# A change to a kernel

A Trainium2 kernel in Tile for eight cores. Each change is traced through the code before it is run; then its result is given, and at the end why.

## The inputs

From the reference program:

~~~python
D_MODEL = 1024
BATCH = 1
SEQ = 256
DEPTH = 2
CHUNK = 64
D_FF = 2816
MIX_W = 256
N_BRANCH = 4
S5_GROUPS = 16
S5_GROUP_CH = MIX_W // S5_GROUPS
S5_STATE = 64
POOL_WINDOWS = (2, 4, 8, 16)
POOL_GROUP_CH = MIX_W // len(POOL_WINDOWS)
RW_HEAD = 64
RW_HEADS = MIX_W // RW_HEAD
RW_W_RANK = 64
RW_A_RANK = 64
RW_G_RANK = 128
RW_GN_EPS = 64e-5
CONV_W = 3
NORM_EPS = 1e-6
SPLIT_POINTS = tuple(MIX_W * i for i in range(1, 9))
IN_WIDTH = 8 * MIX_W + N_BRANCH * D_MODEL
kernel_name = 'hybrid_gated_s5_pool_rwkv7_shortconv_macaron'
~~~

The reference program's inputs, by name, type and shape, before any split over the cores:

~~~text
x: bfloat16 [1, 256, 1024]
ffn1_norm: bfloat16 [2, 1024]
ffn1_w_gate: bfloat16 [2, 1024, 2816]
ffn1_w_up: bfloat16 [2, 1024, 2816]
ffn1_w_down: bfloat16 [2, 2816, 1024]
mix_norm: bfloat16 [2, 1024]
w_in: bfloat16 [2, 1024, 6144]
s5_lambda_re: bfloat16 [2, 16, 64]
s5_lambda_im: bfloat16 [2, 16, 64]
s5_log_dt: bfloat16 [2, 16]
s5_b_re: bfloat16 [2, 16, 64, 16]
s5_b_im: bfloat16 [2, 16, 64, 16]
s5_c_re: bfloat16 [2, 16, 16, 64]
s5_c_im: bfloat16 [2, 16, 16, 64]
s5_d: bfloat16 [2, 256]
s5_w_glu: bfloat16 [2, 256, 256]
pool_w: bfloat16 [2, 4, 64, 64]
pool_scale: bfloat16 [2, 256]
rwkv_mu_rkv: bfloat16 [2, 3, 256]
rwkv_mu_wag: bfloat16 [2, 3, 1024]
rwkv_w0: bfloat16 [2, 256]
rwkv_w1: bfloat16 [2, 1024, 64]
rwkv_w2: bfloat16 [2, 64, 256]
rwkv_a0: bfloat16 [2, 256]
rwkv_a1: bfloat16 [2, 1024, 64]
rwkv_a2: bfloat16 [2, 64, 256]
rwkv_g1: bfloat16 [2, 1024, 128]
rwkv_g2: bfloat16 [2, 128, 256]
rwkv_k_k: bfloat16 [2, 256]
rwkv_k_a: bfloat16 [2, 256]
rwkv_r_k: bfloat16 [2, 4, 64]
rwkv_ln_w: bfloat16 [2, 256]
rwkv_ln_b: bfloat16 [2, 256]
conv_w: bfloat16 [2, 3, 256]
w_branch: bfloat16 [2, 4, 256, 1024]
w_out: bfloat16 [2, 1024, 1024]
ffn2_norm: bfloat16 [2, 1024]
ffn2_w_gate: bfloat16 [2, 1024, 2816]
ffn2_w_up: bfloat16 [2, 1024, 2816]
ffn2_w_down: bfloat16 [2, 2816, 1024]
final_norm: bfloat16 [1024]
~~~

## The kernel

This version passes the check below. Parts that the changes do not touch are left out, as marked.

~~~python
import math
import numpy as np
import ml_dtypes
import concourse.bass as bass
from concourse import mybir
BF = mybir.dt.bfloat16
F32 = mybir.dt.float32
ACT = mybir.ActivationFunctionType
ALU = mybir.AluOpType
MULT, ADD, SUB, MAX = ALU.mult, ALU.add, ALU.subtract, ALU.max
D, S, F, L = 1024, 256, 2816, 2
FC = F // 8
KAPPA = 0.5 * math.exp(-0.5)
BIG = 2.0 ** 40
LNBIG = 40.0 * math.log(2.0)
MAGIC = 1.5 * 2.0 ** 23
def input_shard_spec():
    c8 = ("core_a", "core_b", "hbm")
    return {
        "ffn1_w_gate": (None, None, c8), "ffn1_w_up": (None, None, c8), "ffn1_w_down": (None, c8, None),
        "ffn2_w_gate": (None, None, c8), "ffn2_w_up": (None, None, c8), "ffn2_w_down": (None, c8, None),
        "x": (None, c8, None),
# ... lines 23 to 29 left out
def _const_tables():
# ... lines 31 to 46 left out
    MA = [strict, incl, incl]
    cols = [ident, iota, strict, m8t, m8n, l128n] + lv + MA
    ct = np.concatenate(cols, 1).astype(ml_dtypes.bfloat16)
    pw = np.zeros((4, 256, 256), np.float32)
    ss = np.arange(256)[:, None]
    tt = np.arange(256)[None, :]
    for g, w in enumerate((2, 4, 8, 16)):
        pw[g] = ((ss <= tt) & (ss > tt - w)) / np.minimum(tt + 1, w) - (ss == tt)
    return ct, pw.astype(ml_dtypes.bfloat16)
def kernel(tc, ins, outs):
    nc = tc.nc
    out = outs[0]
    G = [list(range(8))]
    pin = [False]
    class Ordered:
        def __init__(self, eng):
            self.eng = eng
        def __getattr__(self, name):
            f = getattr(self.eng, name)
            if not callable(f):
                return f
            def call(*a, **k):
                r = f(*a, **k)
                if pin[0] and hasattr(r, "ins"):
                    tc.keep_in_program_order(r)
                return r
            return call
    V, A, P = Ordered(nc.vector), Ordered(nc.scalar), Ordered(nc.gpsimd)
    class T:
        @staticmethod
        def matmul(*a, **k):
            return tc.keep_in_program_order(nc.tensor.matmul(*a, **k))
        @staticmethod
        def transpose(*a, **k):
            return tc.keep_in_program_order(nc.tensor.transpose(*a, **k))
# ... lines 82 to 88 left out
    oth0 = head * 64 + (1 - half) * 32
    from contextlib import ExitStack
    with ExitStack() as es:
        cp = es.enter_context(tc.sbuf_pool(name="consts", bufs=1))
        wp = es.enter_context(tc.sbuf_pool(name="wts", bufs=2))
        mp = es.enter_context(tc.sbuf_pool(name="mixw", bufs=1))
        xp = es.enter_context(tc.sbuf_pool(name="xch", bufs=1))
        kp = es.enter_context(tc.sbuf_pool(name="work", bufs=1))
        pp = es.enter_context(tc.psum_pool(name="pp", bufs=4))
        pq_ = es.enter_context(tc.psum_pool(name="pq", bufs=3))
        pw_ = es.enter_context(tc.psum_pool(name="pw", bufs=1))
        def ps(shape=(128, 512), dt=F32, name="ps"):
            return pp.tile(list(shape), dt, tag="ps", name=name)
        def psb(shape=(128, 512), dt=F32, name="psb"):
            return pq_.tile(list(shape), dt, tag="psb", name=name)
        wps = pw_.tile([128, 512], F32, tag="psw", name="wps")
        def wt(shape, dt, name):
            return kp.tile(list(shape), dt, tag=ALIAS.get(name, name), name=name)
        ALIAS = {f"sn{j}": f"sm{j}" for j in range(4)}
        ALIAS.update(ph="sm0", rd="sm1", mt0="lp", th="th", zz="zz")
        rbuf = [xp.tile([128, 2, 8, 128], BF, name=f"rbuf{i}") for i in range(2)]
        hbuf = [xp.tile([128, 8, 256], BF, name=f"hbuf{i}") for i in range(2)]
        ybuf = [[xp.tile([128, 2, 256], BF, name=f"yb{l}_{g}") for g in range(4)] for l in range(L)]
        xr = cp.tile([32, 1024], BF, name="xr")
        nc.sync.dma_start(out=xr[:], in_=ins["x"][0])
        ct = cp.tile([128, ct_np.shape[1] - 384], BF, name="ct")
        idt = cp.tile([128, 384], BF, name="idt")
        nc.scalar.dma_start(out=idt[:], in_=ct_d[:, 0:384])
        o = [0]
        def col(n):
            o[0] += n
            return ct[:, o[0] - n:o[0]]
# ... lines 121 to 126 left out
        MA = col(384).rearrange("p (a t) -> p a t", a=3)
        gr_ = cp.tile([56, 128], BF, name="gr_")
# ... lines 129 to 131 left out
        mur = cp.tile([48, 128], BF, name="mur")
        SHARED = ("gw", "la", "lb", "stk", "rkv", "glu", "s5z", "s5b")
        def src8(src, n=8):
            return src.to_broadcast([1, n])
        def hold(dst, src):
            P.tensor_copy(dst, src)
        def load_mix_a(l, src):
            w = s5w[l]
            def mt(shape, dt, name):
                tag = name if name in SHARED else f"{name}{l}"
                return mp.tile(list(shape), dt, tag=tag, name=f"{name}{l}")
            win = ins["w_in"][l].rearrange("(k p) c -> p k c", p=128)
            rkv = mt([128, 8, 256], BF, "rkv")
            raw = mp.tile([128, 8, 256], BF, tag="lraw", name="lraw")
# ... lines 146 to 162 left out
            def prep_lora():
                for j, (a, b) in enumerate(((0, 64), (64, 128), (128, 256))):
                    P.tensor_tensor(lb[:, :, a:b], raw[:, :, a:b], muf[:, l, j, :].unsqueeze(2).to_broadcast([128, 8, b - a]), MULT)
                V.tensor_tensor(la[:], raw[:], lb[:], SUB)
# ... lines 167 to 176 left out
            def prep_pv():
                V.tensor_copy(pv[0:64, 0:8], pvb[:, :, l])
                V.tensor_scalar(pv[0:64, 8:10], pv[0:64, 0:2], 0.5, None, MULT)
                V.tensor_scalar(pv[0:64, 10:11], pv[0:64, 3:4], -0.5, 1.0, MULT, ADD)
                V.tensor_scalar(pv[0:64, 11:12], pv[0:64, 3:4], 0.5, None, MULT)
                V.tensor_scalar(pv[0:64, 12:15], pv[0:64, 5:8], -1.0, 1.0, MULT, ADD)
                V.tensor_copy(pv[64:128, 0:15], pv[0:64, 0:15])
                V.tensor_scalar(brk[:], blk2[:], pv[:, 4:5], None, MULT)
# ... lines 185 to 191 left out
        def load_mix_b(l, src):
            w = s5w[l]
            def mt(shape, dt, name):
                tag = name if name in SHARED else f"{name}{l}"
                return mp.tile(list(shape), dt, tag=tag, name=f"{name}{l}")
# ... lines 197 to 202 left out
            def prep_sv():
                V.tensor_copy(svf[:], svb[:, :, l])
                for j in range(3):
                    V.tensor_scalar(cd[:, j, :], ident[0:32, 0:32], svf[:, 2 + j:3 + j], None, MULT)
# ... lines 207 to 223 left out
            def prep_glu():
                for q in range(2):
                    for j in range(2):
                        P.tensor_copy(glp[:, q, j, :].rearrange("p (r i) -> p r i", r=8),
                                      glu[:, q, :].rearrange("p (r j i) -> p j r i", r=8, j=2)[:, j])
# ... lines 229 to 234 left out
        def load_s5(l, w):
            def mt(shape, dt, name):
                return mp.tile(list(shape), dt, tag=f"{name}{l}", name=f"{name}{l}")
            f = mt([128, 24], F32, "s5f")
            def c(k):
                return f[:, k:k + 1]
            def prep_a():
                V.tensor_copy(f[:, 0:3], s5p[:, :, l])
                A.activation(c(3), c(2), ACT.Exp)
                V.tensor_tensor(c(4), c(0), c(3), MULT)
                A.activation(c(5), c(4), ACT.Exp)
# ... lines 246 to 302 left out
        def load_ffn(nm, l, src=None):
            g = wp.tile([128, 8, FC], BF, tag="wg", name="wg")
            u = wp.tile([128, 8, FC], BF, tag="wu", name="wu")
            d = wp.tile([128, 3, 1024], BF, tag="wd", name="wd")
# ... lines 307 to 319 left out
        ones = cp.tile([128, 128], BF, name="ones")
        V.memset(ones[:], 1.0)
        mhalf = cp.tile([128, 2], F32, name="mhalf")
        V.memset(mhalf[:], -0.5)
        cst = cp.tile([128, 4], F32, name="cst")
# ... lines 325 to 327 left out
        dum = cp.tile([1, 2], F32, name="dum")
        o1f = cp.tile([128, 128], F32, name="o1f")
        V.memset(o1f[:], 1.0)
        shp = [cp.tile([128, 129], F32, name=f"shp{j}") for j in range(2)]
        shp2 = cp.tile([64, 257], F32, name="shp2")
# ... lines 333 to 335 left out
        cz = cp.tile([32, 258], BF, name="cz")
        V.memset(cz[:, 0:2], 0.0)
        cp2 = cp.tile([128, 129], F32, name="cp2")
        V.memset(cp2[:, 0:1], 0.0)
        blk2 = cp.tile([128, 2], BF, name="blk2")
# ... lines 341 to 343 left out
        fil = cp.tile([128, 512], BF, name="fil")
        V.memset(fil[:], 0.0)
        identf = cp.tile([128, 128], F32, name="identf")
# ... lines 347 to 349 left out
        s5p = cp.tile([128, 3, 2], BF, name="s5p")
# ... lines 351 to 354 left out
        s5b = cp.tile([128, 2, 2, 16], BF, name="s5b")
        s5c = cp.tile([32, 2, 2, 128], BF, name="s5c")
# ... lines 357 to 362 left out
        svb = cp.tile([32, 5, 2], BF, name="svb")
# ... lines 364 to 367 left out
        gnf = cp.tile([128, 56], F32, name="gnf")
        muf = cp.tile([128, 2, 3, 8], BF, name="muf")
        pvb = cp.tile([64, 8, 2], BF, name="pvb")
# ... lines 371 to 376 left out
        lnb = cp.tile([128, 2, 2, 64], BF, name="lnb")
# ... lines 378 to 381 left out
        pwt = cp.tile([128, 2, 256], BF, name="pwt")
        nc.sync.dma_start(out=pwt[:], in_=pw_d[bass.ds(head, 1), :, :].rearrange("a (b p) t -> p (a b) t", p=128))
        xt = cp.tile([128, 8, 32], F32, name="xt")
        NSEM = 1 + 6 * 3 + L * 4
        all_out = [t[:] for t in rbuf + hbuf] + [t[:] for l in range(L) for t in ybuf[l]]
        with tc.collective(replica_groups=G, shared_outs=all_out, sems=NSEM) as cc:
            si = [0]
            hi = [0]
            def nsem():
                si[0] += 1
                return cc.sems[si[0] - 1]
            def gather(dst, src):
                s = nsem()
                inc = cc.remote_dma_broadcast_einops(dst[:], src[:], remote_sem=s, repeat="R p f -> S p R f")
                cc.wait_inc(s, inc, acquire=[dst[:]])
            def warm(lhsT, n):
                for _ in range(n):
                    T.matmul(wps[:], lhsT=lhsT, rhs=fil[:], start=True, stop=True)
            def preload(func, src):
                A.activation(dum[0:1, 0:1], src, func, scale=0.0, bias=cst[0:1, 2:3])
            def norm(gi, nxt):
                sq = wt([128, 8, 32], BF, "sq")
                xg = wt([128, 8, 32], F32, "xg")
                pst = ps([128, 32], F32, "pst")
                for hh in range(2):
                    ks = slice(4 * hh, 4 * hh + 4)
                    A.activation(sq[:, ks], xt[:, ks], ACT.Square)
                    P.tensor_tensor(xg[:, ks], xt[:, ks], gnf[:, gi + 4 * hh:gi + 4 * hh + 4].unsqueeze(2).to_broadcast([128, 4, 32]), MULT)
                    for k in range(4 * hh, 4 * hh + 4):
                        T.matmul(pst[:], lhsT=ones[:], rhs=sq[:, k, :], start=(k == 0), stop=(k == 7))
                warm(sq[:, 4:8, :].rearrange("p k s -> p (k s)"), 3)
                ms = wt([128, 32], F32, "ms")
                A.activation(ms[:], pst[:], ACT.Sqrt, scale=1.0 / D, bias=cst[:, 0:1])
                rs = wt([128, 32], F32, "rs")
                V.reciprocal(rs[:], ms[:])
                if nxt is not None:
                    preload(nxt, ms[0:1, 0:1])
                hn = kp.tile([128, 8, 32], BF, tag="hn", name="hn")
                V.tensor_tensor(hn[:], xg[:], rs[:].unsqueeze(1).to_broadcast([128, 8, 32]), MULT)
                return hn
            def norm_gather(gi, nxt):
                hn = norm(gi, nxt)
                warm(hn[:, 0:4, :].rearrange("p k s -> p (k s)"), 5)
                hb = hbuf[hi[0] % 2]
                hi[0] += 1
                s = nsem()
                inc = cc.remote_dma_broadcast_einops(hb[:], hn[:].rearrange("p k s -> p (k s)"), remote_sem=s, repeat="R p f -> S p R f")
                cc.wait_inc(s, inc, acquire=[hb[:]])
                return hb
            ri = [0]
            def push_reduce(mm, scale):
# ... lines 433 to 435 left out
                for hh in range(2):
                    pt = kp.tile([128, 8, 4, 32], BF, tag=f"part{hh}", name=f"part{hh}")
# ... lines 438 to 457 left out
            def ffn(hb, wts, mid=()):
# ... lines 459 to 461 left out
                for c in range(3):
# ... lines 463 to 472 left out
                    sg = kp.tile([128, 256], F32, tag="sg", name="sg")
# ... lines 474 to 480 left out
                def mm(b):
                    if b >= 6:
                        pd = ps([128, 256], F32, f"pd{b}")
                        for c in range(2):
                            T.matmul(pd[:], lhsT=d[:, c, 128 * b:128 * b + 128], rhs=act[:, c, :], start=(c == 0), stop=False)
                    else:
                        pd = pds[b]
                    T.matmul(pd[:], lhsT=d[0:96, 2, 128 * b:128 * b + 128], rhs=act[0:96, 2, :], start=False, stop=True)
                    return pd[:]
                push_reduce(mm, 0.5)
            def proj(dst, wt_, c0, m, hb, last=True):
                for k in range(8):
                    T.matmul(dst, lhsT=wt_[:, k, c0:c0 + m], rhs=hb[:, :, 32 * k:32 * k + 32], start=(k == 0), stop=(last and k == 7))
            def proj_shift(dst, wt_, c0, m, hb):
                d3 = dst.rearrange("p (r s) -> p r s", r=8)
                for k in range(8):
                    T.matmul(d3[:, :, 1:32], lhsT=wt_[:, k, c0:c0 + m], rhs=hb[:, :, 32 * k:32 * k + 31], start=False, stop=False)
                    T.matmul(d3[:, 1:8, 0:1], lhsT=wt_[:, k, c0:c0 + m], rhs=hb[:, 0:7, 32 * k + 31:32 * k + 32], start=False, stop=(k == 7))
            def bcast_y(l, g, src):
                s = nsem()
                dst = ybuf[l][g]
                inc = cc.remote_dma_broadcast_einops(dst[:], src[:], remote_sem=s, repeat="R (j i) f -> S (R i) j f", sizes={"j": 2})
                cc.wait_inc(s, inc, acquire=[dst[:]])
            def mixer(l, hb, w):
                pv = w["pv"]
                def pc(j, p=slice(0, 128)):
                    return pv[p, j:j + 1]
                H = (slice(0, 64), slice(64, 128))
                TQ = (slice(0, 128), slice(128, 256))
                sv = {}
                pin[0] = True
                late = []
                def defer(n, fn):
                    late.append([n, fn])
                def background():
                    svf = w["svf"]
                    pst = psb([128, 256], F32, "pstk")
                    sv["pst"] = pst
                    for k in range(8):
                        T.matmul(pst[:], lhsT=w["stk"][:, k, :], rhs=hb[:, :, 32 * k:32 * k + 32], start=(k == 0), stop=(k == 7))
                        yield
                    ua = wt([32, 256], BF, "ua")
                    stks = wt([128, 256], F32, "stks")
                    sv["stks"] = stks
                    sv["e_ua"] = lambda: A.copy(ua[:], pst[0:32, :])
                    sv["e_stk"] = lambda: A.copy(stks[:], pst[:])
                    pvu = psb([128, 256], F32, "pvu")
                    for k in range(8):
                        T.matmul(pvu[:], lhsT=w["rkv"][:, k, 128:256], rhs=hb[:, :, 32 * k:32 * k + 32], start=(k == 0), stop=(k == 7))
                        yield
                    vv = wt([64, 256], BF, "vv")
                    ubs = wt([64, 256], BF, "ubs")
                    def e_pvu():
                        A.activation(shp2[:, 1:257], pvu[0:64, :], ACT.Copy, scale=pc(7, H[0]))
                        A.copy(ubs[:], pvu[64:128, :])
                        V.scalar_tensor_tensor(vv[:], pvu[0:64, :], pc(14, H[0]), shp2[:, 0:256], MULT, ADD)
                    sv["e_pvu"] = e_pvu
                    pbu = psb([128, 2, 256], F32, "pbu")
                    cs = w["cs"]
                    cos, sin = cs[:, 0, :], cs[:, 1, :]
                    m = [wt([128, 256], F32, f"sm{j}") for j in range(4)]
                    bus = wt([128, 2, 256], F32, "bus")
                    def e_bus():
                        A.copy(bus[:], pbu[:])
                        P.tensor_tensor(m[0][:], bus[:, 0, :], cos, MULT)
                        P.tensor_tensor(m[1][:], bus[:, 1, :], sin, MULT)
                        P.tensor_tensor(m[0][:], m[0][:], m[1][:], ADD)
                        P.tensor_tensor(m[2][:], bus[:, 1, :], cos, MULT)
                        P.tensor_tensor(m[3][:], bus[:, 0, :], sin, MULT)
                        P.tensor_tensor(m[2][:], m[2][:], m[3][:], SUB)
                    sv["e_bus"] = e_bus
                    gr = wt([128, 256], F32, "gr")
                    gi = wt([128, 256], F32, "gi")
                    mg = w["mag"].to_broadcast([128, 256])
                    n = [wt([128, 256], F32, f"sn{j}") for j in range(4)]
                    hr = wt([128, 256], BF, "hr")
                    him = wt([128, 256], BF, "him")
                    def s5_scan():
                        V.tensor_tensor_scan(gr[:], mg, m[0][:], 0.0, MULT, ADD)
                        V.tensor_tensor_scan(gi[:], mg, m[2][:], 0.0, MULT, ADD)
                        P.tensor_tensor(n[0][:], gr[:], cos, MULT)
                        P.tensor_tensor(n[1][:], gi[:], sin, MULT)
                        P.tensor_tensor(hr[:], n[0][:], n[1][:], SUB)
                        P.tensor_tensor(n[2][:], gi[:], cos, MULT)
                        P.tensor_tensor(n[3][:], gr[:], sin, MULT)
                        P.tensor_tensor(him[:], n[2][:], n[3][:], ADD)
                    sv["s5"] = s5_scan
                    for j in range(2):
                        T.matmul(pbu[:, j, :], lhsT=w["bt"][:, j, :], rhs=ua[:], start=True, stop=True)
                        yield
                    plg = psb([128, 256], F32, "plg")
                    d3 = plg[:].rearrange("p (r s) -> p r s", r=8)
# ... lines 573 to 580 left out
                    defer(3, lambda: A.activation(lgs[:], plg[:], ACT.Tanh, scale=0.5))
                    pvt = psb([128, 2, 64], BF, "pvt")
                    for q in range(2):
                        T.transpose(pvt[:, q, :], vv[:, TQ[q]], ident[0:64, 0:64])
                    vt = wt([128, 2, 64], BF, "vt")
                    defer(3, lambda: A.copy(vt[:], pvt[:]))
                    sv["vt"] = vt
                    yield
                    pub = psb([128, 2, 64], BF, "pub")
                    for q in range(2):
                        T.transpose(pub[:, q, :], ubs[:, TQ[q]], ident[0:64, 0:64])
                    ubt = wt([128, 2, 64], BF, "ubt")
                    defer(3, lambda: A.copy(ubt[:], pub[:]))
                    yield
                    gth = wt([128, 4, 256], F32, "gth")
                    sv["gth"] = gth
                    def gate(g):
                        pgt = psb([128, 256], F32, "pgt")
                        for k in range(8):
                            T.matmul(pgt[:], lhsT=w["gw"][:, k, 128 * g:128 * g + 128], rhs=hb[:, :, 32 * k:32 * k + 32], start=(k == 0), stop=(k == 7))
                            yield
                        defer(3, lambda: A.activation(gth[:, g, :], pgt[:], ACT.Tanh, scale=0.5))
                    yield from gate(3)
                    pg = psb([128, 2, 64], F32, "pgg")
                    for q in range(2):
                        T.matmul(pg[:, q, :], lhsT=lgs[:, TQ[q]], rhs=w["lg2"][:], start=True, stop=False)
                        T.matmul(pg[:, q, :], lhsT=ones[:], rhs=w["lg2"][:], start=False, stop=True)
                    gsb = wt([128, 2, 64], F32, "gsb")
                    defer(3, lambda: A.copy(gsb[:], pg[:]))
                    sv["gsb"] = gsb
                    yield
                    ppl = psb([64, 256], F32, "ppl")
                    for q in range(2):
                        T.matmul(ppl[:], lhsT=ubt[:, q, :], rhs=pwt[:, q, :], start=(q == 0), stop=(q == 1))
                        yield
                    pl = wt([64, 256], BF, "pl")
                    defer(3, lambda: A.copy(pl[:], ppl[:]))
                    pcv = psb([32, 256], F32, "pcv")
                    for j in range(3):
                        T.matmul(pcv[:], lhsT=w["cd"][:, j, :], rhs=cz[:, j:j + 256], start=(j == 0), stop=(j == 2))
                        yield
                    yd = wt([32, 256], BF, "yd")
                    def e_yd():
                        V.tensor_tensor(yd[:], pcv[:], stks[64:96, :], MULT)
                        bcast_y(l, 3, yd[:])
                    defer(2, e_yd)
                    pyb = psb([32, 256], F32, "pyb")
                    T.matmul(pyb[:], lhsT=w["pw"][:], rhs=pl[:], start=True, stop=True)
                    yb = wt([32, 256], BF, "ybv")
                    def e_yb():
                        A.activation(yb[:], pyb[:], ACT.Copy, scale=svf[:, 1:2])
                        bcast_y(l, 1, yb[:])
                    defer(2, e_yb)
                    yield
                    pys = psb([32, 256], F32, "pys")
                    T.matmul(pys[:], lhsT=w["ctt"][:, 0, :], rhs=hr[:], start=True, stop=False)
                    T.matmul(pys[:], lhsT=w["ctt"][:, 1, :], rhs=him[:], start=False, stop=True)
                    uf = wt([32, 256], F32, "uf")
                    A.activation(uf[:], stks[0:32, :], ACT.Copy, scale=svf[:, 0:1])
                    ys = wt([32, 256], F32, "ys")
                    yq = wt([32, 256], F32, "yq")
                    ga = wt([32, 256], BF, "ga")
                    def g1():
                        V.tensor_tensor(ys[:], pys[:], uf[:], ADD)
                        V.scalar_tensor_tensor(yq[:], ys[:], 0.044715, ys[:], MULT, MULT)
                        V.scalar_tensor_tensor(yq[:], yq[:], 1.0, ys[:], ADD, MULT)
                        A.activation(yq[:], yq[:], ACT.Tanh, scale=0.7978845608028654)
                    def g3():
                        V.scalar_tensor_tensor(ga[:], yq[:], 1.0, ys[:], ADD, MULT)
                        bcast_y(l, 0, ga[:])
                    yield
                    defer(2, g1)
                    defer(5, g3)
                    yield from gate(1)
                    yield from gate(0)
                    yield from gate(2)
                def conv_in():
                    V.tensor_tensor(cz[:, 2:258], sv["pst"][96:128, :], sv["stks"][32:64, :], MULT)
                bg = background()
                def fill(n):
                    for _ in range(n):
                        end = next(bg, "end") == "end"
                        for e in list(late):
                            e[0] -= 1
                            if e[0] <= 0:
                                late.remove(e)
                                e[1]()
                        if end and not late:
                            break
                prk = ps([128, 256], F32, "prk")
                proj(prk[:], w["rkv"], 0, 128, hb)
                plw = ps([128, 256], F32, "plw")
                proj(plw[:], w["la"], 0, 128, hb, last=False)
                proj_shift(plw[:], w["lb"], 0, 128, hb)
                def lerp(j, src, dt):
                    s_ = shp[j]
                    z = wt([128, 128], dt, f"rkvs{j}")
                    A.activation(s_[H[0], 1:129], src[:, 0:128], ACT.Copy, scale=pc(5 + j, H[0]))
                    A.activation(s_[H[1], 0:129], src[:, 127:256], ACT.Copy, scale=pc(5 + j, H[0]))
                    for q in range(2):
                        V.scalar_tensor_tensor(z[H[q], :], src[:, TQ[q]], pc(12 + j, H[0]), s_[H[q], 0:128], MULT, ADD)
                    return z
                kk_ = lerp(1, prk[64:128, :], F32)
                k2 = wt([128, 128], BF, "k2")
                A.activation(k2[:], kk_[:], ACT.Square, scale=pc(2))
                psn = ps([128, 2], F32, "psn")
                T.matmul(psn[:], lhsT=k2[:], rhs=blk2[:], start=True, stop=True)
# ... lines 688 to 692 left out
                V.tensor_copy(rb2[:], r2[:].unsqueeze(2).to_broadcast([128, 2, 64]))
                fill(8)
                lw = wt([128, 256], BF, "lw")
                A.activation(lw[0:64], plw[0:64], ACT.Tanh)
                V.tensor_copy(lw[64:128], plw[64:128])
                fill(1)
                sv["e_ua"]()
                pz = [ps([128, 128], F32, f"pz{j}") for j in range(2)]
                for j in range(2):
                    for q in range(2):
                        T.matmul(pz[j][H[q], :], lhsT=w["l2"][H[j], :], rhs=lw[H[j], TQ[q]], start=True, stop=True)
                thw = wt([128, 128], F32, "thw")
                A.activation(thw[:], pz[0][:], ACT.Tanh, scale=0.5, bias=pc(8))
                V.tensor_tensor_scan(cp2[:, 1:129], thw[:], o1f[:], 0.0, ADD, ADD)
                tha = wt([128, 128], F32, "tha")
                A.activation(tha[:], pz[1][:], ACT.Tanh, scale=0.5, bias=pc(9))
                b1 = wt([128, 128], F32, "b1")
                V.scalar_tensor_tensor(b1[:], tha[:], 1.0, kk_[:], ADD, MULT)
                pr2 = ps([128, 128], F32, "pr2b")
                T.matmul(pr2[:], lhsT=rb2[:].rearrange("p q c -> p (q c)"), rhs=identf[:], start=True, stop=True)
                bb = wt([128, 128], F32, "bbv")
                V.scalar_tensor_tensor(bb[:], b1[:], pc(2), pr2[:], MULT, MULT)
                ep = wt([128, 129], F32, "ep")
                en = wt([128, 128], F32, "en")
                A.activation(ep[:], cp2[:], ACT.Exp, scale=-KAPPA)
                A.activation(en[:], cp2[:, 1:129], ACT.Exp, scale=KAPPA, bias=cst[:, 1:2])
                AR = wt([128, 2, 128], BF, "AR")
                Bt = wt([128, 128], BF, "Bt")
                Kt = wt([128, 128], BF, "Kt")
                Bt2 = wt([128, 128], BF, "Bt2")
                Kt2 = wt([128, 128], BF, "Kt2")
                V.scalar_tensor_tensor(AR[:, 0, :], kk_[:], pc(2), ep[:, 0:128], MULT, MULT)
                V.tensor_tensor(Bt[:], bb[:], en[:], MULT)
                fill(9)
                sv["e_bus"]()
                kf = wt([128, 128], F32, "kf")
                A.activation(kf[:], tha[:], ACT.Identity, scale=pc(11), bias=pc(10))
                sv["e_stk"]()
                pN = []
                for q in range(2):
                    p_ = ps([128, 2, 128], F32, f"pN{q}")
                    T.matmul(p_[:, 0, :], lhsT=Bt[H[q]], rhs=AR[H[q], 0, :], start=True, stop=True)
                    T.matmul(p_[:, 1, :], lhsT=AR[H[q], 0, :], rhs=Bt[H[q]], start=True, stop=True)
                    pN.append(p_)
                QQ = []
                for q in range(2):
# ... lines 739 to 744 left out
                NL = []
                def lvl(i):
                    t_ = wt([128, 2, 128], BF, f"NL{i}")
                    V.tensor_tensor(t_[:], NTd[:], lvm[i].unsqueeze(1).to_broadcast([128, 2, 128]), MULT)
                    NL.append(t_)
                lvl(0)
                k32 = wt([128, 128], F32, "k32")
                P.tensor_tensor(k32[:], kk_[:], kf[:], MULT)
                P.tensor_tensor(Kt[:], k32[:], en[:], MULT)
                def ar(q):
                    return AR[H[q]].rearrange("p a t -> p (a t)")
                def ev(q, dst, src):
                    if q == 0:
                        V.tensor_copy(dst, src)
                    else:
                        A.copy(dst, src)
                N2, Yq, N4, XX = [None] * 2, [None] * 2, [None] * 2, [None] * 2
                fill(4)
                for q in range(2):
                    n, nt = QQ[q]
                    pq = ps([128, 2, 128], F32, f"pq{q}")
                    T.matmul(pq[:, 0, :], lhsT=nt, rhs=n, start=True, stop=True)
                    T.matmul(pq[:, 1, :], lhsT=n, rhs=nt, start=True, stop=True)
                    N2[q] = wt([128, 2, 128], BF, f"N2{q}")
                    ev(q, N2[q][:], pq[:])
                for i in range(1, 4):
                    lvl(i)
                A128 = wt([128, 128], BF, "A128")
                V.tensor_tensor(A128[:], pN[1][:, 1, :], l128n, MULT)
                dcy = ep[0:64, 128:129]
                A.activation(Bt2[H[1]], Bt[H[0]], ACT.Copy, scale=dcy)
                sv["e_pvu"]()
                fill(3)
                for q in range(2):
                    n, nt = QQ[q]
# ... lines 780 to 785 left out
                    T.matmul(py[:, 1, :], lhsT=n, rhs=ident, start=False, stop=False)
                    T.matmul(py[:, 1, :], lhsT=ident, rhs=N2[q][:, 1, :], start=False, stop=False)
                    T.matmul(py[:, 1, :], lhsT=N2[q][:, 0, :], rhs=nt, start=False, stop=True)
                    p4 = ps([128, 128], F32, f"p4{q}")
                    T.matmul(p4[:], lhsT=N2[q][:, 0, :], rhs=N2[q][:, 1, :], start=True, stop=True)
                    Yq[q] = wt([128, 2, 128], BF, f"Y{q}")
                    ev(q, Yq[q][:], py[:])
                    N4[q] = wt([128, 128], BF, f"N4{q}")
                    ev(q, N4[q][:], p4[:])
                rr = lerp(0, prk[0:64, :], F32)
                V.tensor_tensor(AR[:, 1, :], rr[:], ep[:, 1:129], MULT)
                rk = wt([128, 128], BF, "rk")
                P.tensor_tensor(rk[:], rr[:], k32[:], MULT)
                A.activation(Kt2[H[1]], Kt[H[0]], ACT.Copy, scale=dcy)
                fill(2)
                def merge(q, X, Pm, nm, need_x=True):
                    first = Pm is None
                    px = ps([128, 2, 128], F32, f"px{q}")
                    Xn = wt([128, 2, 128], BF, nm)
                    if need_x:
                        T.matmul(px[:, 0, :], lhsT=ident, rhs=X[:, 0, :], start=True, stop=False)
                        T.matmul(px[:, 0, :], lhsT=N4[q][:] if first else X[:, 1, :], rhs=X[:, 0, :] if first else Pm, start=False, stop=True)
                    T.matmul(px[:, 1, :], lhsT=ident, rhs=X[:, 1, :], start=True, stop=False)
                    T.matmul(px[:, 1, :], lhsT=X[:, 0, :] if first else Pm, rhs=N4[q][:] if first else X[:, 1, :], start=False, stop=True)
                    if need_x:
                        ev(q, Xn[:], px[:])
                    else:
                        ev(q, Xn[:, 1, :], px[:, 1, :])
                    return Xn
                for q in range(2):
                    XX[q] = merge(q, Yq[q], None, f"Xa{q}")
                    fill(2)
                conv_in()
                sv["s5"]()
                def pairs_a():
                    p_ = psb([128, 3, 128], F32, "pka")
                    T.matmul(p_[:, 0:2, :], lhsT=Kt[H[0]], rhs=ar(0), start=True, stop=True)
                    T.matmul(p_[:, 2, :], lhsT=Bt[H[0]], rhs=AR[H[0], 1, :], start=True, stop=True)
                    t_ = wt([128, 3, 128], BF, "SA")
                    V.tensor_tensor(t_[:], p_[:], MA, MULT)
                    sv["SA"] = t_
                def pairs_b():
                    p_ = psb([128, 3, 128], F32, "pkb")
                    T.matmul(p_[:, 0:2, :], lhsT=Kt[H[1]], rhs=ar(1), start=True, stop=True)
                    T.matmul(p_[:, 2, :], lhsT=Bt[H[1]], rhs=AR[H[1], 1, :], start=True, stop=True)
                    t_ = wt([128, 3, 128], BF, "SB")
                    V.tensor_tensor(t_[:], p_[:], MA, MULT)
                    sv["SB"] = t_
                def pairs_c():
                    p_ = psb([128, 4, 128], F32, "pkc")
                    T.matmul(p_[:, 0:2, :], lhsT=Kt2[H[1]], rhs=ar(1), start=True, stop=True)
                    T.matmul(p_[:, 2, :], lhsT=Bt2[H[1]], rhs=AR[H[1], 1, :], start=True, stop=True)
                    T.matmul(p_[:, 3, :], lhsT=AR[H[1], 0, :], rhs=Bt2[H[1]], start=True, stop=True)
                    t_ = wt([128, 4, 128], BF, "SC")
                    A.activation(t_[:], p_[:], ACT.Copy, scale=BIG)
                    sv["SC"] = t_
                def rhs():
                    vt, SA, SB, SC = sv["vt"], sv["SA"], sv["SB"], sv["SC"]
                    p_ = psb([128, 2, 64], F32, "prhs")
                    T.matmul(p_[:, 0, :], lhsT=SA[:, 0, :], rhs=vt[:, 0, :], start=True, stop=True)
                    T.matmul(p_[:, 1, :], lhsT=SC[:, 0, :], rhs=vt[:, 0, :], start=True, stop=False)
                    T.matmul(p_[:, 1, :], lhsT=SB[:, 0, :], rhs=vt[:, 1, :], start=False, stop=True)
                    R = wt([128, 2, 64], BF, "RR")
                    A.copy(R[:], p_[:])
                    sv["R"] = R
                def bonus():
                    pbo = psb([128, 2], F32, "pbo")
                    T.matmul(pbo[:], lhsT=rk[:], rhs=w["brk"][:], start=True, stop=True)
                    bon = wt([128, 2], F32, "bon")
                    A.copy(bon[:], pbo[:])
                    bv = wt([128, 2, 64], F32, "bv")
                    vt, gsb = sv["vt"], sv["gsb"]
                    for q in range(2):
                        V.scalar_tensor_tensor(bv[:, q, :], vt[:, q, :], bon[:, q:q + 1], lnb[:, 1, l, :], MULT, ADD)
                    pgb = wt([128, 2, 64], F32, "pgb")
                    P.tensor_tensor(pgb[:], gsb[:], bv[:], MULT)
                    lgw = wt([128, 2, 64], F32, "lgw")
                    P.tensor_tensor(lgw[:], gsb[:], lnb[:, 0, l, :].unsqueeze(1).to_broadcast([128, 2, 64]), MULT)
                    sv["pgb"], sv["lgw"] = pgb, lgw
                extra = [pairs_a, pairs_c, pairs_b, rhs]
                for i in range(3):
                    Pms = []
                    for q in range(2):
                        pm = ps([128, 128], F32, f"pm{q}")
                        T.matmul(pm[:], lhsT=NL[i][:, q, :], rhs=XX[q][:, 0, :], start=True, stop=True)
                        Pm = wt([128, 128], BF, f"Pm{q}{i % 2}")
                        A.copy(Pm[:], pm[:])
                        Pms.append(Pm)
                        fill(1)
                    if extra:
                        extra.pop(0)()
                    for q in range(2):
                        XX[q] = merge(q, XX[q], Pms[q][:], f"X{'ba'[i % 2]}{q}", need_x=(i < 2))
                        fill(2)
                for e in extra:
                    e()
                SA, SB, SC, R, vt = sv["SA"], sv["SB"], sv["SC"], sv["R"], sv["vt"]
                XT = [XX[q][:, 1, :] for q in range(2)]
                Ys, Us = [], []
# ... lines 885 to 888 left out
                T.matmul(pys1[:, 64:192], lhsT=XT[1], rhs=SC[:, 3, :], start=True, stop=True)
                for q, p_ in ((0, pys0), (1, pys1)):
                    y_ = wt([128, 64 + 128 * q], BF, f"Ys{q}")
                    ev(q, y_[:], p_[:])
                    Ys.append(y_)
                ph_ = ps([128, 128], F32, "phh")
                T.matmul(ph_[:], lhsT=ident, rhs=ident, start=True, stop=False)
                T.matmul(ph_[:], lhsT=A128[:], rhs=XT[1], start=False, stop=True)
                IH = wt([128, 128], BF, "IH")
                V.tensor_copy(IH[:], ph_[:])
                fill(2)
                Pm_ = []
                for q in range(2):
                    pm = ps([128, 64], F32, f"pms{q}")
                    T.matmul(pm[:], lhsT=NL[3][:, q, :], rhs=Ys[q][:, 0:64], start=True, stop=True)
                    Pm = wt([128, 64], BF, f"Ps{q}")
                    ev(q, Pm[:], pm[:])
                    Pm_.append(Pm)
                fill(2)
                bonus()
                pwt_ = ps([128, 128], F32, "pwt_")
                T.matmul(pwt_[:], lhsT=Ys[1][:, 64:192], rhs=IH[:], start=True, stop=True)
                for q in range(2):
                    pu = ps([128, 64], F32, f"pu{q}")
                    T.matmul(pu[:], lhsT=ident, rhs=Ys[q][:, 0:64], start=True, stop=False)
                    T.matmul(pu[:], lhsT=XT[q], rhs=Pm_[q][:], start=False, stop=True)
                    u_ = wt([128, 64], BF, f"Us{q}")
                    ev(q, u_[:], pu[:])
                    Us.append(u_)
                WT = wt([128, 128], BF, "WT")
                A.copy(WT[:], pwt_[:])
                fill(4)
                U1 = Us[0]
                pu2 = ps([128, 64], F32, "pu2")
                T.matmul(pu2[:], lhsT=ident, rhs=Us[1][:], start=True, stop=False)
                T.matmul(pu2[:], lhsT=WT[:], rhs=U1[:], start=False, stop=True)
                U2 = wt([128, 64], BF, "U2")
                V.tensor_copy(U2[:], pu2[:])
                po = [ps([128, 64], F32, f"po{q}") for q in range(2)]
                T.matmul(po[0][:], lhsT=SA[:, 1, :], rhs=vt[:, 0, :], start=True, stop=False)
                T.matmul(po[0][:], lhsT=SA[:, 2, :], rhs=U1[:], start=False, stop=True)
# ... lines 930 to 933 left out
                yc = wt([32, 256], BF, "yc")
                pgb, lgw = sv["pgb"], sv["lgw"]
                y1s, rvs = [], []
                for q in range(2):
                    bst = wt([128, V.BN_STATS_DIM], F32, f"bst{q}")
                    bag = wt([128, V.BN_AGGR_DIM], F32, f"bag{q}")
                    V.bn_stats(bst[:], po[q][:])
                    V.bn_aggr(bag[:], bst[:])
                    V.tensor_scalar(bag[:, 1:2], bag[:, 1:2], 64e-5, None, ADD)
                    rv = wt([128, 1], F32, f"rv{q}")
                    P.tensor_tensor(rv[:], bag[:, 1:2], mhalf[:, 0:1], ALU.pow)
                    y1 = wt([128, 64], F32, f"y1{q}")
                    V.scalar_tensor_tensor(y1[:], po[q][:], bag[:, 0:1], lgw[:, q, :], SUB, MULT)
                    y1s.append(y1)
                    rvs.append(rv)
                fill(8)
                for q in range(2):
                    yt = wt([128, 64], BF, f"yt{q}")
                    V.scalar_tensor_tensor(yt[:], y1s[q][:], rvs[q][:], pgb[:, q, :], MULT, ADD)
                    pyt = ps([32, 128], BF, f"pyt{q}")
                    T.transpose(pyt[:], yt[:, 0:32], ident)
                    A.copy(yc[:, 128 * q:128 * q + 128], pyt[:])
                bcast_y(l, 2, yc[:])
                fill(1000)
                gth = sv["gth"]
                wb = w["wb"]
                wo = w["wo"]
# ... lines 961 to 963 left out
                def branch(g, dst, src):
                    pb = ps([128, 256], F32, "pbr")
                    for q in range(2):
                        T.matmul(pb[:], lhsT=wb[:, g, q, :], rhs=src[:, q, :], start=(q == 0), stop=(q == 1))
                    V.scalar_tensor_tensor(dst, gth[:, g, :], 1.0, pb[:], ADD, MULT)
                def m3_part(b):
                    pd = (ps if b not in (3, 4, 5) else psb)([128, 256], F32, f"pd{b}")
                    T.matmul(pd[:], lhsT=wo[:, 128 * b:128 * b + 128], rhs=m3[:], start=True, stop=False)
                    return pd
                branch(3, tmp[3][:], ybuf[l][3])
                branch(1, tmp[1][:], ybuf[l][1])
                V.tensor_tensor(tmp[3][:], tmp[3][:], tmp[1][:], ADD)
                V.tensor_scalar(tmp[3][:], tmp[3][:], 2.0, None, MULT)
                pgl = psb([128, 2, 256], F32, "pgl")
                ga8 = ybuf[l][0]
                for j in range(2):
# ... lines 980 to 982 left out
                tg = wt([128, 2, 256], F32, "tg")
                A.activation(tg[:], pgl[:], ACT.Tanh, scale=0.25)
                ya = wt([128, 2, 256], BF, "ya")
                V.scalar_tensor_tensor(ya[:], tg[:], 1.0, ga8[:], ADD, MULT)
                branch(0, tmp[0][:], ya)
                V.scalar_tensor_tensor(m3[:], tmp[0][:], 0.5, tmp[3][:], MULT, ADD)
                warm(ones[:], 3)
                preload(ACT.Sqrt, tg[0:1, 0, 0:1])
                pds = [m3_part(b) for b in range(6)]
                branch(2, m2[:], ybuf[l][2])
                def mm(b):
                    pd = pds[b] if b < 6 else m3_part(b)
                    T.matmul(pd[:], lhsT=wo[:, 128 * b:128 * b + 128], rhs=m2[:], start=False, stop=True)
                    return pd[:]
# ... lines 997 to 1007 left out
            GI = {(0, 0): 0, (0, 1): 8, (1, 0): 16, (1, 1): 24, (2, 0): 32, (2, 1): 40}
# ... lines 1009 to 1017 left out
            def h1(hb):
                return hb[0:1, 0, 0:1]
# ... lines 1020 to 1045 left out
~~~

## The check

Each version is built for the chip and then run in the instruction-level simulator with its race detector on. The run must end, and the outputs must be finite and agree with the reference within bounds. A version can fail by a data race, a semaphore race, a deadlock, NaN or inf, wrong values, a read of memory that it has not written, or a refusal by the build. The simulator fills memory that was never written with NaN and refuses most reads of bytes that still belong to an earlier tile. Tile gives a tile its slot at its first write; tiles of one tag take their slots in the order in which the code first writes them, while other ready work may be reordered; a deadlock over slots is found when the kernel is built.

## Change 1, to the kernel above

~~~diff
--- before.py
+++ after.py
@@ -95,13 +95,11 @@
         xp = es.enter_context(tc.sbuf_pool(name="xch", bufs=1))
         kp = es.enter_context(tc.sbuf_pool(name="work", bufs=1))
         pp = es.enter_context(tc.psum_pool(name="pp", bufs=4))
-        pq_ = es.enter_context(tc.psum_pool(name="pq", bufs=3))
-        pw_ = es.enter_context(tc.psum_pool(name="pw", bufs=1))
+        pq_ = es.enter_context(tc.psum_pool(name="pq", bufs=4))
         def ps(shape=(128, 512), dt=F32, name="ps"):
             return pp.tile(list(shape), dt, tag="ps", name=name)
         def psb(shape=(128, 512), dt=F32, name="psb"):
             return pq_.tile(list(shape), dt, tag="psb", name=name)
-        wps = pw_.tile([128, 512], F32, tag="psw", name="wps")
         def wt(shape, dt, name):
             return kp.tile(list(shape), dt, tag=ALIAS.get(name, name), name=name)
         ALIAS = {f"sn{j}": f"sm{j}" for j in range(4)}
@@ -395,6 +393,7 @@
                 inc = cc.remote_dma_broadcast_einops(dst[:], src[:], remote_sem=s, repeat="R p f -> S p R f")
                 cc.wait_inc(s, inc, acquire=[dst[:]])
             def warm(lhsT, n):
+                wps = psb([128, 512], F32, "wps")
                 for _ in range(n):
                     T.matmul(wps[:], lhsT=lhsT, rhs=fil[:], start=True, stop=True)
             def preload(func, src):
@@ -523,7 +522,11 @@
                     stks = wt([128, 256], F32, "stks")
                     sv["stks"] = stks
                     sv["e_ua"] = lambda: A.copy(ua[:], pst[0:32, :])
-                    sv["e_stk"] = lambda: A.copy(stks[:], pst[:])
+                    uf = wt([32, 256], F32, "uf")
+                    def e_stk():
+                        A.copy(stks[:], pst[:])
+                        A.activation(uf[:], pst[0:32, :], ACT.Copy, scale=svf[:, 0:1])
+                    sv["e_stk"] = e_stk
                     pvu = psb([128, 256], F32, "pvu")
                     for k in range(8):
                         T.matmul(pvu[:], lhsT=w["rkv"][:, k, 128:256], rhs=hb[:, :, 32 * k:32 * k + 32], start=(k == 0), stop=(k == 7))
@@ -623,34 +626,33 @@
                     def e_yd():
                         V.tensor_tensor(yd[:], pcv[:], stks[64:96, :], MULT)
                         bcast_y(l, 3, yd[:])
-                    defer(2, e_yd)
+                    sv["e_yd"] = e_yd
+                    pys = psb([32, 256], F32, "pys")
+                    T.matmul(pys[:], lhsT=w["ctt"][:, 0, :], rhs=hr[:], start=True, stop=False)
+                    T.matmul(pys[:], lhsT=w["ctt"][:, 1, :], rhs=him[:], start=False, stop=True)
+                    ys = wt([32, 256], F32, "ys")
+                    yq = wt([32, 256], F32, "yq")
+                    ga = wt([32, 256], BF, "ga")
+                    def g1():
+                        V.tensor_tensor(ys[:], pys[:], uf[:], ADD)
+                    def g2():
+                        V.scalar_tensor_tensor(yq[:], ys[:], 0.044715, ys[:], MULT, MULT)
+                    def g3():
+                        V.scalar_tensor_tensor(yq[:], yq[:], 1.0, ys[:], ADD, MULT)
+                        A.activation(yq[:], yq[:], ACT.Tanh, scale=0.7978845608028654)
+                    def g4():
+                        V.scalar_tensor_tensor(ga[:], yq[:], 1.0, ys[:], ADD, MULT)
+                        bcast_y(l, 0, ga[:])
+                    sv["g"] = [g1, g2, g3, g4]
+                    yield
                     pyb = psb([32, 256], F32, "pyb")
                     T.matmul(pyb[:], lhsT=w["pw"][:], rhs=pl[:], start=True, stop=True)
                     yb = wt([32, 256], BF, "ybv")
                     def e_yb():
                         A.activation(yb[:], pyb[:], ACT.Copy, scale=svf[:, 1:2])
                         bcast_y(l, 1, yb[:])
-                    defer(2, e_yb)
+                    sv["e_yb"] = e_yb
                     yield
-                    pys = psb([32, 256], F32, "pys")
-                    T.matmul(pys[:], lhsT=w["ctt"][:, 0, :], rhs=hr[:], start=True, stop=False)
-                    T.matmul(pys[:], lhsT=w["ctt"][:, 1, :], rhs=him[:], start=False, stop=True)
-                    uf = wt([32, 256], F32, "uf")
-                    A.activation(uf[:], stks[0:32, :], ACT.Copy, scale=svf[:, 0:1])
-                    ys = wt([32, 256], F32, "ys")
-                    yq = wt([32, 256], F32, "yq")
-                    ga = wt([32, 256], BF, "ga")
-                    def g1():
-                        V.tensor_tensor(ys[:], pys[:], uf[:], ADD)
-                        V.scalar_tensor_tensor(yq[:], ys[:], 0.044715, ys[:], MULT, MULT)
-                        V.scalar_tensor_tensor(yq[:], yq[:], 1.0, ys[:], ADD, MULT)
-                        A.activation(yq[:], yq[:], ACT.Tanh, scale=0.7978845608028654)
-                    def g3():
-                        V.scalar_tensor_tensor(ga[:], yq[:], 1.0, ys[:], ADD, MULT)
-                        bcast_y(l, 0, ga[:])
-                    yield
-                    defer(2, g1)
-                    defer(5, g3)
                     yield from gate(1)
                     yield from gate(0)
                     yield from gate(2)
@@ -723,7 +725,7 @@
                 Kt2 = wt([128, 128], BF, "Kt2")
                 V.scalar_tensor_tensor(AR[:, 0, :], kk_[:], pc(2), ep[:, 0:128], MULT, MULT)
                 V.tensor_tensor(Bt[:], bb[:], en[:], MULT)
-                fill(9)
+                fill(15)
                 sv["e_bus"]()
                 kf = wt([128, 128], F32, "kf")
                 A.activation(kf[:], tha[:], ACT.Identity, scale=pc(11), bias=pc(10))
@@ -792,11 +794,6 @@
                     ev(q, Yq[q][:], py[:])
                     N4[q] = wt([128, 128], BF, f"N4{q}")
                     ev(q, N4[q][:], p4[:])
-                rr = lerp(0, prk[0:64, :], F32)
-                V.tensor_tensor(AR[:, 1, :], rr[:], ep[:, 1:129], MULT)
-                rk = wt([128, 128], BF, "rk")
-                P.tensor_tensor(rk[:], rr[:], k32[:], MULT)
-                A.activation(Kt2[H[1]], Kt[H[0]], ACT.Copy, scale=dcy)
                 fill(2)
                 def merge(q, X, Pm, nm, need_x=True):
                     first = Pm is None
@@ -815,8 +812,13 @@
                 for q in range(2):
                     XX[q] = merge(q, Yq[q], None, f"Xa{q}")
                     fill(2)
+                rr = lerp(0, prk[0:64, :], F32)
+                V.tensor_tensor(AR[:, 1, :], rr[:], ep[:, 1:129], MULT)
+                rk = wt([128, 128], BF, "rk")
+                P.tensor_tensor(rk[:], rr[:], k32[:], MULT)
+                A.activation(Kt2[H[1]], Kt[H[0]], ACT.Copy, scale=dcy)
+                sv["s5"]()
                 conv_in()
-                sv["s5"]()
                 def pairs_a():
                     p_ = psb([128, 3, 128], F32, "pka")
                     T.matmul(p_[:, 0:2, :], lhsT=Kt[H[0]], rhs=ar(0), start=True, stop=True)
@@ -896,7 +898,8 @@
                 T.matmul(ph_[:], lhsT=A128[:], rhs=XT[1], start=False, stop=True)
                 IH = wt([128, 128], BF, "IH")
                 V.tensor_copy(IH[:], ph_[:])
-                fill(2)
+                sv["g"][0]()
+                fill(3)
                 Pm_ = []
                 for q in range(2):
                     pm = ps([128, 64], F32, f"pms{q}")
@@ -904,7 +907,8 @@
                     Pm = wt([128, 64], BF, f"Ps{q}")
                     ev(q, Pm[:], pm[:])
                     Pm_.append(Pm)
-                fill(2)
+                sv["g"][1]()
+                fill(3)
                 bonus()
                 pwt_ = ps([128, 128], F32, "pwt_")
                 T.matmul(pwt_[:], lhsT=Ys[1][:, 64:192], rhs=IH[:], start=True, stop=True)
@@ -917,6 +921,7 @@
                     Us.append(u_)
                 WT = wt([128, 128], BF, "WT")
                 A.copy(WT[:], pwt_[:])
+                sv["g"][2]()
                 fill(4)
                 U1 = Us[0]
                 pu2 = ps([128, 64], F32, "pu2")
@@ -946,7 +951,11 @@
                     V.scalar_tensor_tensor(y1[:], po[q][:], bag[:, 0:1], lgw[:, q, :], SUB, MULT)
                     y1s.append(y1)
                     rvs.append(rv)
-                fill(8)
+                    if q == 0:
+                        sv["g"][3]()
+                sv["e_yd"]()
+                sv["e_yb"]()
+                fill(10)
                 for q in range(2):
                     yt = wt([128, 64], BF, f"yt{q}")
                     V.scalar_tensor_tensor(yt[:], y1s[q][:], rvs[q][:], pgb[:, q, :], MULT, ADD)
~~~

### Trace

1. The diff in order.
 - Pools: `pq_` goes from 3 to 4 bufs, `pw_` goes, and the shared `wps` is removed.
 - `warm`: takes a fresh `psb` tile per call.
 - `e_stk`: also writes `uf` from `pst[0:32]`.
 - `background`: `pys` moves ahead of `pyb`. `e_yd`, `e_yb` and g1 to g4 leave `defer` for `sv`.
 - `fill(9)` becomes `fill(15)`.
 - The `rr`/`rk`/`Kt2` block moves below the first merge, and `s5` goes before `conv_in`.
 - The `sv["g"]` calls, `e_yd`, `e_yb` and changed fill counts are placed in the tail.

2. PSUM space. Before: 4 + 3 + 1 = 8 banks; after: 4 + 4 = 8. The Trainium skill's PSUM page gives 8 banks of 2 KiB per partition. A `[128,512]` F32 tile is 2048 bytes, one bank. The sum fits.

3. `warm`. Is a `psb` tile that nobody reads a hazard? Its matmuls are its only accesses, each with start=True, so the tile can be released once they finish. This closes.

4. `uf`. `A.activation(uf[:], pst[0:32, :], ACT.Copy, scale=svf[:, 0:1])` reads PSUM on ScalarE, which the skill allows. `pst` is complete after call 8, and `svf` is bound at the top of the generator. `uf` is written in `e_stk`, long before g1. `pst` stays held until `conv_in`, as it already had to.

5. The moved `rr` block. `AR[:, 1, :]`, `rk` and `Kt2` are first read in the pairs and in `bonus`. `merge` uses `Yq` and `N4`, not these. `s5_scan` reads m[0] and m[2], which `e_bus` wrote. `hr` and `him` must be written before the code of `pys`; step 7 checks this.

6. Generator calls. Calls 1 to 8 are `pst`, 9 to 16 `pvu`, 17 and 18 `pbu`. The `plg` section begins at 19, with Y yields in lines 573 to 580, which are left out. The `pvt` transposes of `vv` then come at call 19 + Y. Counting on from there:
 - `pub`: 20+Y
 - gate(3): 21+Y to 28+Y
 - `pgg`: 29+Y
 - `ppl`: 30+Y and 31+Y
 - `pcv`: 32+Y to 34+Y
 - `pys`: 35+Y
 - `pyb`: 36+Y
 - gate(1): 37+Y to 44+Y
 - gate(0): from 45+Y

 Main-line totals after the change: 8, 9, 24 (`fill(15)`), 28 (`fill(4)`, then `e_pvu`), 31, 33, 35 and 37 (first merges), then 43, 49 and 55 over the three levels. After 55 comes the leftover `rhs`.

7. Does `fill(15)` bring a read too early? `e_ua` comes at 9, before 17, and `s5` at 37. `plg` starts at 19, before `e_bus` at 24, so `pst`, `pvu`, `pbu` and `plg` are four live tiles in four slots, which fits. The transposes read `vv` at 19+Y while `e_pvu` is emitted after 28, so Y of 9 or less would read `vv` before its writer. Y is not printed. A three-term projection over 8 k-steps, yielding once per step in the plain part and once in the shifted part, would give Y = 16. That value is a working figure only. With it `vv` is read at call 35, after `e_pvu`; `pys` is at 51, after `s5` at 37.

8. `psb` slots with Y = 16. At 35 to 37 the live tiles are `pst`, `plg`, `pvt` and `pub`. gate(3) at 37 needs one of these. The Tanh into `lgs` runs at the end of call 37 and depends only on `plg`; ScalarE work ahead of it comes from earlier PE work. It can run and free a slot, so this closes.
 - Level 0: `pka` with gate(3)'s `pgt`, two tiles.
 - Level 1: `pkc`, `pgt` and `pgg`; `ppl` at 46 makes four. The gate and `gsb` reads run at 47.
 - `pcv` starts at 48. `ppl` is read at 50.
 - Level 2: `pys` at 51, `pkb` after it, and `pyb` at 52. With `pcv` that is four, and `pkb` is freed by the VectorE write of `SB`.
 - Call 53: gate(1) first writes its `pgt`, in the slot of `pkb`.

9. State after call 55, when `for e in extra: e()` runs `rhs`. Are four `psb` tiles held?
 - `pcv` is read by `e_yd`, now emitted after the `y1` loop.
 - `pys` is read by g1, now emitted after `V.tensor_copy(IH[:], ph_[:])`.
 - `pyb` is read by `e_yb`, after the `y1` loop.
 - gate(1)'s `pgt` has had k = 0 to 2 of 8; its last matmul is call 60, with the Tanh deferred beyond that.

 `prhs` is a fifth tile. Its first matmul needs a slot from one of these four.

10. Can any of the four be freed without `prhs`? Matmuls go through `T`, which keeps all PE work in program order, so the rest of gate(1) stands behind `prhs`. g1 itself needs only `pys` and `uf`, but it is a `V` call with `pin[0] = True`, behind the `IH` copy. That copy reads `ph_`, whose matmuls are emitted after `prhs` on the same ordered PE stream. `e_yd` and `e_yb` stand behind `po`, later still: `e_yd` on VectorE behind `y1`, and `e_yb` on ScalarE behind `A.copy(R[:], p_[:])`, which reads `prhs` itself. So each release waits for an instruction behind `prhs`, and `prhs` waits for a release: a closed cycle. The old `defer(2, …)` calls emitted these reads within a few fill steps of the writes.

11. Dependence on Y. For Y from 10 to 18, gate(1) has started by call 55 and its Tanh, run at 47+Y, is not yet emitted, so the count of four holds. For Y of 9 or less, step 7 fails first in the text with an unwritten `vv`. Y of 19 or 20 would let `prhs` take a free slot; at 21 or more, `sv["g"]` could be missing after the tail begins. The eight hidden lines leave this open, but most of the range fails.

12. Remaining places. In the tail, g2 to g4 follow g1 in VectorE order, and `yq` and `ga` are written before they are read. `bcast_y` takes semaphores in a new code order, but each call takes its own, so no semaphore is shared.

13. Weighing: the slot cycle at `prhs` is met whenever gate(1) has begun, and follows from the pinned PE, VectorE and ScalarE orders rather than from timing. A `vv` read too early is the lesser possibility, tied to a small Y. The forecast is a deadlock over the `psb` slots, found when the kernel is built.

Verdict before the run: it deadlocks (chance of passing: 12 in 100).

### Result

The version deadlocked.

~~~text
concourse.bass_interp.DeadlockException: Deadlock detected!
Tile prhs_991 (needed by I-992, InstMatmult from kernel.py::78) is waiting for a slot of tag 'psb' of pool 'pq' (bufs=4); all of that tag's slots are held by pcv_949, pgt_982, pyb_979, pys_963.
If the tiles on a line above must be live at the same time, raise bufs= for their tag or give some of them another tag.
Core 0, ins I-993, InstMatmult from kernel.py::78 deadlocked waiting for instruction I-992, InstMatmult from kernel.py::78 to start in instruction I-993
Core 0, ins I-994, InstMatmult from kernel.py::78 deadlocked waiting for instruction I-993, InstMatmult from kernel.py::78 to start in instruction I-994
Core 0, ins I-996, InstTensorCopy from kernel.py::69 deadlocked waiting for instruction I-992, InstMatmult from kernel.py::78 to complete in instruction I-996
Core 0, ins I-996, InstTensorCopy from kernel.py::69 deadlocked waiting for instruction I-994, InstMatmult from kernel.py::78 to complete in instruction I-996
Core 0, ins I-998, InstMatmult from kernel.py::78 deadlocked waiting for instruction I-996, InstTensorCopy from kernel.py::69 to complete in instruction I-998
Core 0, ins I-1000, InstMatmult from kernel.py::78 deadlocked waiting for instruction I-996, InstTensorCopy from kernel.py::69 to complete in instruction I-1000
Core 0, ins I-1001, InstMatmult from kernel.py::78 deadlocked waiting for instruction I-1000, InstMatmult from concourse/kernels
~~~

## Trying a fix

Steps 9 and 10 already found this cycle: prhs_991 waits while pcv_949, pgt_982, pyb_979 and pys_963 hold all four psb slots. `sv["e_yb"] = e_yb` strands pyb behind R. A repair must emit one release before prhs; deferring e_yb alone suffices, and g1 to g4 and e_yd keep their places.

~~~diff
--- before.py
+++ after.py
@@ -652,5 +652,5 @@
                         A.activation(yb[:], pyb[:], ACT.Copy, scale=svf[:, 1:2])
                         bcast_y(l, 1, yb[:])
-                    sv["e_yb"] = e_yb
+                    defer(2, e_yb)
                     yield
                     yield from gate(1)
@@ -955,5 +955,4 @@
                         sv["g"][3]()
                 sv["e_yd"]()
-                sv["e_yb"]()
                 fill(10)
                 for q in range(2):
~~~

With Y = 16, e_yb is emitted after call 53, so prhs takes pyb's slot beside pcv, pys and gate(1)'s tile. g1 then frees pys. At bonus the live tiles are pcv, two gate tiles and pbo, which is four; gate(1)'s Tanh follows at 63 and e_yd before gate(2). Risks are the left-out uses of psb in the second half and the new broadcast order 1, 0, 3, 2. The count closes at every printed place, so a pass is likelier. Chance of passing: 83 in 100.

The patched version passed the check.

The run confirms that one earlier release suffices for the check; the patched version was not run on a chip. It cures the slot cycle and gives up only the late place of `e_yb`, so ScalarE takes that copy, and branch 1's broadcast goes out, in the last level. "A repair must emit one release before prhs" is too strong: the message also offers another tag. The forecast's Y = 16 rests on left-out lines.

## Why change 1 failed

The rule comes from the check's text and the code: a tile takes its slot at its first write, tiles of one tag are first written in code order, and pinned instructions stay in order on their engine. A tag therefore deadlocks when all of its slots are held and every holder's last access stands behind the next first write. In the first kernel `defer(2, e_yd)`, `defer(2, e_yb)` and `defer(2, g1)` emitted the reads a few fills after the writes, ahead of any matmul that needed their slots.

On a chip. The build stops while the instructions are being ordered, so no program exists and nothing reaches a chip.

The trace in hindsight. The forecast was right. Steps 9 and 10 decided it, and they hold. Steps 6 and 11 left Y open because of the left-out lines; steps 7 to 9 used the working figure Y = 16. The ids bear it out: if tiles and instructions share one counter, as `prhs_991` before I-992 suggests, then from `pys_963` through `pairs_b`, one merge, `pyb_979`, `pgt_982`, one gate matmul, the second merge and two more gate matmuls the count reaches exactly 991. That is three gate(1) matmuls by call 55, as step 9 says. It also likely settles the doubts in steps 7 and 11: with Y = 16 `vv` is read at call 35, after `e_pvu`, and the patched version leaves that order as it is.

To carry over. When a change moves the reads of rotating PSUM tiles later in the code, count the tiles of that tag still unread at every later first write, and check whether each release stands behind that write in a pinned engine order.
